# A change to a kernel

A Trainium2 kernel in raw Bass. Each change is traced through the code before it is run; then its result is given, and at the end why.

## The inputs

From the reference program:

~~~python
D_MODEL = 1024
BATCH = 1
SEQ = 1024
DEPTH = 1
CHUNK = 64
HG_HEADS = 4
HG_DK = 128
HG_DV = 128
HG_QK_W = HG_HEADS * HG_DK
HG_V_W = HG_HEADS * HG_DV
ATT_HEADS = 8
ATT_KV_HEADS = 2
ATT_GROUP = ATT_HEADS // ATT_KV_HEADS
ATT_DH = 64
ATT_Q_W = ATT_HEADS * ATT_DH
ATT_KV_W = ATT_KV_HEADS * ATT_DH
WINDOW = 128
WINDOW_CHUNKS = WINDOW // CHUNK
MIX_W = HG_V_W + ATT_Q_W
IN_WIDTHS = (HG_QK_W, HG_QK_W, HG_V_W, HG_V_W, ATT_Q_W, ATT_KV_W, ATT_KV_W)
IN_DIM = sum(IN_WIDTHS)
IN_SPLITS = tuple(sum(IN_WIDTHS[:i + 1]) for i in range(len(IN_WIDTHS) - 1))
N_BUCKETS = 32
MAX_DISTANCE = 128
N_GROUPS = 4
EXPERTS_PER_GROUP = 8
N_EXPERTS = N_GROUPS * EXPERTS_PER_GROUP
TOP_K = 2
D_EXPERT = 512
EXPERT_BLOCK = 256
ALPHA = (2.0 * DEPTH) ** 0.25
BETA = (8.0 * DEPTH) ** -0.25
EPS = 1e-5
kernel_name = "hybrid_hgrn2_swa_sink_hmoe_block"
_drawn_inputs = setup_inputs
def setup_inputs(seed: int = 0) -> dict:
    key = jax.random.key(seed)
    ks = jax.random.split(key, 24)
    L, D = DEPTH, D_MODEL
    def nrm(k, shape, scale):
        return jax.random.normal(k, shape, jnp.float32) * scale
    col_scale = jnp.concatenate([
        jnp.ones((2 * HG_QK_W,), jnp.float32), jnp.full((HG_V_W,), BETA, jnp.float32),
        jnp.ones((HG_V_W + ATT_Q_W + ATT_KV_W,), jnp.float32), jnp.full((ATT_KV_W,), BETA, jnp.float32)])
    return {
        "x": nrm(ks[0], (BATCH, SEQ, D), 1.0),
        "c": nrm(ks[1], (BATCH, D), 1.0),
        "w_in": nrm(ks[2], (L, D, IN_DIM), D ** -0.5) * col_scale,
        "b_in": nrm(ks[3], (L, IN_DIM), 0.02),
        "w_out": nrm(ks[4], (L, MIX_W, D), MIX_W ** -0.5) * BETA,
        "hg_lower": nrm(ks[5], (L + 1, HG_QK_W), 1.0),
        "hg_norm": 1.0 + nrm(ks[6], (L, HG_DV), 0.02),
        "attn_sinks": nrm(ks[7], (L, ATT_HEADS), 0.5),
        "rel_bias": nrm(ks[8], (N_BUCKETS, ATT_HEADS), 0.5),
        "ada_w": nrm(ks[9], (L, D, 6 * D), 0.5 * D ** -0.5),
        "ada_b": nrm(ks[10], (L, 6 * D), 0.02),
        "ln1_g": 1.0 + nrm(ks[11], (L, D), 0.02),
        "ln1_b": nrm(ks[12], (L, D), 0.02),
        "ln2_g": 1.0 + nrm(ks[13], (L, D), 0.02),
        "ln2_b": nrm(ks[14], (L, D), 0.02),
        "w_group": nrm(ks[15], (L, D, N_GROUPS), D ** -0.5),
        "b_group": nrm(ks[16], (L, N_GROUPS), 0.01),
        "w_sub": nrm(ks[17], (L, D, N_EXPERTS), D ** -0.5),
        "b_sub": nrm(ks[18], (L, N_EXPERTS), 0.01),
        "w1": nrm(ks[19], (L, N_EXPERTS, D, D_EXPERT), D ** -0.5),
        "w3": nrm(ks[20], (L, N_EXPERTS, D, D_EXPERT), D ** -0.5) * BETA,
        "w2": nrm(ks[21], (L, N_EXPERTS, D_EXPERT, D), D_EXPERT ** -0.5) * BETA,
    }
def setup_inputs(seed=0):
    import zlib
    import numpy as np
    out = dict(_drawn_inputs(seed))
    spreads = {}
    factors = {'b_in': 8.0,
     'hg_lower': 8.0,
     'hg_norm': 38.069,
     'attn_sinks': 64.0,
     'rel_bias': 8.0,
     'ada_b': 7.154,
     'ln1_g': 7.925,
     'ln1_b': 8.016,
     'ln2_g': 7.618,
     'ln2_b': 7.876,
     'b_group': 64.0,
     'b_sub': 64.0,
     'w_group': 5.041,
     'w_sub': 5.306,
     'w1': 4.964,
     'w3': 4.593,
     'w2': 4.613}
    for name, (base, spread) in spreads.items():
        noise = np.random.default_rng([zlib.crc32(name.encode()), seed]).standard_normal(out[name].shape)
        drawn = base * np.exp(spread * noise) if base else spread * noise
        out[name] = __import__('jax').numpy.asarray(drawn.astype(out[name].dtype))
    for name, factor in factors.items():
        out[name] = (out[name] * factor).astype(out[name].dtype)
    return out
~~~

## The kernel

This version passes the check below. Parts that the changes do not touch are left out, as marked.

~~~python
from contextlib import ExitStack
import numpy as np
import concourse.bass as bass
from concourse import mybir
P = 128
D = 1024
T = 1024
KD = D // P
NT = T // P
CHUNK = 64
HEADS = 4
HALF = 512
UNITS = HEADS * 2
LEVELS = [32, 16, 8, 4, 2, 1]
AH = 8
KVH = 2
GRP = 4
DH = 64
BAND = 192
# ... lines 20 to 29 left out
SLOT = 4096
OUTS = [((1, 1024, 1024), "float32")]
def block_kernel(nc, x, c, w_in, b_in_row, b_in_cols, w_out, hg_lower_cols, hg_norm, attn_sinks, rel_bias,
# ... lines 33 to 37 left out
    with ctx:
        def sb(name, shape, dt=f32):
            return ctx.enter_context(nc.sbuf_tensor(name, shape, dt))
        def sem(name):
            return ctx.enter_context(nc.semaphore(name))
        ring = sb("ring", [P, 6 * SLOT])
        hx = sb("hx", [P, NT * D])
        area = sb("area", [P, 17792])
# ... lines 46 to 55 left out
        def slot(s):
            return ring[:, s * SLOT:(s + 1) * SLOT]
        mixT = ring[:, 4 * SLOT:6 * SLOT].rearrange("p (m t) -> p m t", m=8)
        hT = hx[:, :].rearrange("p (k t) -> p k t", k=KD)
        x2 = hx[:, :].rearrange("p (t d) -> p t d", t=NT)
        ident, tri = cf[:, 0:128], cf[:, 128:256]
        iota48, thresholds = cf[:, 256:304], cf[:, 304:312]
        cut = [0]
        def part(n):
            cut[0] += n
            assert cut[0] <= 17792, cut[0]
            return area[:, cut[0] - n:cut[0]]
        vtok = part(NT * 640).rearrange("p (t v) -> p t v", t=NT)
        kT = part(T)
        bias = part(AH * BAND).rearrange("p (h k) -> p h k", h=AH)
        sa_all = [part(64 + GRP * BAND) for _ in range(2)]
        ptp = part(GRP * CHUNK)
        pto = part(GRP * P)
        hg0 = cut[0]
        sg, fbuf, bcum, kbuf, score, qdec, kdec = (part(HALF) for _ in range(7))
        qbuf = [part(HALF) for _ in range(2)]
# ... lines 77 to 83 stand in the diff
        acc = [part(HALF) for _ in range(2)]
        adarow = part(2048)
# ... lines 86 to 92 stand in the diff
        gt1 = part(D)
        g1, b1 = part(D), part(D)
        xr = [part(D) for _ in range(2)]
        rbuf = [part(D) for _ in range(2)]
# ... lines 97 to 102 left out
        before = part(9 * NE).rearrange("p (t e) -> p t e", t=9)
# ... lines 104 to 107 left out
        cut[0] = 0
# ... lines 109 to 135 left out
        norm, eps = bit(1), bit(1)
        rel_src = bit(AH)
        carry = bit(P)
# ... lines 139 to 141 left out
        eblast = bit(8)
# ... lines 143 to 166 left out
        def bank(b, n=1):
            return ps[:, b * 512:(b + n) * 512]
        diffs_d = nc.dram_tensor("diffs_d", [P, AH, DIFFS], f32).ap()
        gates_d = nc.dram_tensor("gates_d", [2, D], f32).ap()
# ... lines 171 to 177 stand in the diff
        xn_ready, xt_done, xt_evac = sem("xn_ready"), sem("xt_done"), sem("xt_evac")
        ada_summed, mod_done, mod_read, row_out = sem("ada_summed"), sem("mod_done"), sem("mod_read"), sem("row_out")
        lowexp = sem("lowexp")
        rel_rows, trep_done, trep_read, diffs_out, bias_in, bias_ready = (
            sem("rel_rows"), sem("trep_done"), sem("trep_read"), sem("diffs_out"), sem("bias_in"), sem("bias_ready"))
# ... lines 183 to 188 stand in the diff
        s_done, s_shift, p_exp, p_ready, pt_done, pt_evac, o_done, o_evac, sa_read = (sem(n) for n in (
            "s_done", "s_shift", "p_exp", "p_ready", "pt_done", "pt_evac", "o_done", "o_evac", "sa_read"))
        f_ready, lf_ready, scanned, e_in, e_out, x_ready, gram_done, gram_read = (sem(n) for n in (
            "f_ready", "lf_ready", "scanned", "e_in", "e_out", "x_ready", "gram_done", "gram_read"))
        dec_out, kd_in, kd_out, kd_ready, kdt_done, kdt_evac, u_done, st_ready, ho_done, sq_ready, ms_done, head_out = (
            sem(n) for n in ("dec_out", "kd_in", "kd_out", "kd_ready", "kdt_done", "kdt_evac", "u_done", "st_ready",
                             "ho_done", "sq_ready", "ms_done", "head_out"))
        mix_done, mix_read, xr_in, r_in, n2_ready, n2_out, t2_done, t2_evac, rt_done, rt_read = (
            sem("mix_done"), sem("mix_read"), [sem("xr_in0"), sem("xr_in1")], sem("r_in"), sem("n2_ready"),
            [sem("n2_out0"), sem("n2_out1")], sem("t2_done"), sem("t2_evac"), sem("rt_done"), sem("rt_read"))
        rexp_in, rexp_out, onehots, ranked, addr_ready, table_out, scattered, table_in, plan_ready = (sem(n) for n in (
            "rexp_in", "rexp_out", "onehots", "ranked", "addr_ready", "table_out", "scattered", "table_in", "plan_ready"))
        w1_in, w3_in, w2_in = ([sem(f"{n}_in{b}") for b in range(2)] for n in ("w1", "w3", "w2"))
        pick_ready = sem("pick_ready")
        xg_in = [sem(f"xg_in{b}") for b in range(2)]
        xg_t, xT_evac, g_done, u2_done, silu_out, hid_ready, ht_done, ht_evac, y_done, y_act, y_dve = (sem(n) for n in (
            "xg_t", "xT_evac", "g_done", "u2_done", "silu_out", "hid_ready", "ht_done", "ht_evac", "y_done",
            "y_act", "y_dve"))
        y_out = [sem(f"y_out{b}") for b in range(2)]
        ya_in, yb_in = [sem("ya_in0"), sem("ya_in1")], [sem("yb_in0"), sem("yb_in1")]
# ... lines 209 to 217 stand in the diff
        Z_ALL = Z0 + 3 * UNITS
        def arrived(eng, name):
            s, n = place[name]
            eng.wait_ge(piece_in[s], 16 * n)
        def view(name, n=512):
            return slot(place[name][0])[:, 0:KD * n].rearrange("p (k f) -> p k f", k=KD)
# ... lines 224 to 227 left out
        def _(sp):
            def load(name, src, dst):
                s, n = place[name]
                sp.dma_start(dst, src).then_inc(piece_in[s], 16)
            def load_ada(n):
                load(f"ada{n}", ada_v[:, :, n * 512:(n + 1) * 512], view(f"ada{n}"))
            def load_z(name, n=512):
                load(name, w_in_v[:, :, W_COL[name]:W_COL[name] + n], view(name, n))
# ... lines 236 to 257 stand in the diff
                rows = w_out[0, 512 + g * 256:768 + g * 256, :].rearrange("(j p) n -> p j n", p=DH)
                sp.dma_start(wo1[g * DH:(g + 1) * DH, :, :], rows).then_inc(piece_in[0], 16)
            sp.wait_ge(plan_ready, 1)
            pairs = sp.value_load(npi[0:1, 0:1], min_val=1, max_val=MAX_BLOCKS // 2)
            with sp.Fori(0, pairs) as i:
                for b in range(2):
                    j = i * 2 + b
                    e = sp.value_load(ebi[0:1, bass.ds(j, 1)], min_val=0, max_val=NE - 1)
                    sp.wait_ge(g_done, j + 1)
                    sp.dma_start(slot(3 * b), w1[0][bass.ds(e, 1)].rearrange("o (p k) f -> (o p) (k f)", p=P)).then_inc(w1_in[b], 16)
                    sp.wait_ge(u2_done, j + 1)
                    sp.dma_start(slot(3 * b + 1), w3[0][bass.ds(e, 1)].rearrange("o (p k) f -> (o p) (k f)", p=P)).then_inc(w3_in[b], 16)
                    sp.wait_ge(y_done, j * 2 + 1)
                    sp.dma_start(slot(3 * b + 2), w2[0][bass.ds(e, 1)].rearrange("o (p k) f -> (o p) (k f)", p=P)).then_inc(w2_in[b], 16)
# ... lines 272 to 336 left out
        def _(act):
            n_link = [0]
            def link(ins):
                n_link[0] += 1
                ins.then_inc(a_chain, 1)
                act.wait_ge(a_chain, n_link[0])
# ... lines 343 to 352 left out
            def sigmoid(z, col, dst, sem_out):
                act.wait_ge(z_done, z + 1)
                nc.scalar.activation(dst, bank(z % 2), ACT.Exp, bias=nbcols[:, col:col + 1], scale=-1.0).then_inc(z_act, 1)
                act.wait_ge(z_act, z + 1)
                link(nc.scalar.activation(dst, dst, ACT.Ln, bias=ones[:, 0:1]))
                nc.scalar.activation(dst, dst, ACT.Exp, scale=-1.0).then_inc(sem_out, 1)
# ... lines 359 to 366 left out
                act.dma_start(adac[:, kind, :], ada_b[0, kind * D:(kind + 1) * D].rearrange("(p k) -> p k", p=P)).then_inc(cols_in, 16)
            act.dma_start(bcols, b_in_cols).then_inc(cols_in, 16)
            act.dma_start(lowc, hg_lower_cols.rearrange("p (r h) -> p r h", r=2)).then_inc(cols_in, 16)
            act.dma_start(norm, hg_norm[0].rearrange("(p o) -> p o", o=1)).then_inc(cols_in, 16)
            act.dma_start(sink, attn_sinks.broadcast_to([P, AH])).then_inc(rows_in, 16)
            act.dma_start(vrow, b_in_row.broadcast_to([P, 640])).then_inc(rows_in, 16)
            act.dma_start(rel_src[0:32], rel_bias).then_inc(rows_in, 16)
            for i, kind in enumerate((2, 5)):
                act.dma_start(adarow[0:1, i * D:(i + 1) * D], ada_b[0:1, kind * D:(kind + 1) * D]).then_inc(rows_in, 16)
            act.wait_ge(cols_in, 16 * 8)
            act.wait_ge(set_up, 4)
# ... lines 378 to 381 left out
            nc.scalar.activation(ecols[:, 0, :], ecols[:, 0, :], ACT.Exp, scale=-1.0).then_inc(cond_e, 1)
            act.wait_ge(lowexp, 1)
            nc.scalar.activation(lowc, lowc, ACT.Exp).then_inc(lowexp, 1)
# ... lines 385 to 396 left out
            for z in range(Z0):
                act.wait_ge(z_done, z + 1)
                half = z % 2
# ... lines 400 to 402 left out
            def attn_exp(n):
                act.wait_ge(s_shift, n + 1)
                lo = CHUNK if n < 2 else 0
                v = sa_all[n % 2][:, 64:].rearrange("p (h k) -> p h k", h=GRP)[:, :, lo:]
                nc.scalar.activation(v, v, ACT.Exp)
                nc.scalar.activation(esink[:, n % 2, :], esink[:, n % 2, :], ACT.Exp).then_inc(p_exp, 1)
            def attn_evac(n):
                i, g = n // 2, n % 2
                act.wait_ge(pt_done, n + 1)
                last = nc.scalar.activation(pto, bank(4), ACT.Copy)
                if i:
                    last = nc.scalar.activation(ptp[CHUNK:P, :], bank(5)[CHUNK:P, 0:GRP * CHUNK], ACT.Copy)
                last.then_inc(pt_evac, 1)
            def attn_out(n):
                i, g = n // 2, n % 2
                act.wait_ge(o_done, n + 1)
                nc.scalar.activation(mixT[g * DH:(g + 1) * DH, 4:8, i * P:(i + 1) * P],
                                     bank(4)[g * DH:(g + 1) * DH, :].rearrange("p (j t) -> p j t", j=GRP),
                                     ACT.Copy).then_inc(o_evac, 1)
# ... lines 422 to 428 stand in the diff
                dst = (sg, qbuf[period % 2], mixT[:, h, half * HALF:(half + 1) * HALF])[which]
# ... lines 430 to 473 stand in the diff
                act.dma_start(dst, src.broadcast_to([P, D])).then_inc(r_in, 16)
            for t in range(2):
# ... lines 476 to 478 left out
            act.dma_start(br[:, 0:NG], b_group.broadcast_to([P, NG])).then_inc(r_in, 16)
            act.dma_start(br[:, NG:36], b_sub.broadcast_to([P, NE])).then_inc(r_in, 16)
# ... lines 481 to 534 left out
        def _(dve):
            n_link = [0]
            def link(ins):
                n_link[0] += 1
                ins.then_inc(v_chain, 1)
                dve.wait_ge(v_chain, n_link[0])
# ... lines 541 to 559 left out
            def ada_sum(n):
                arrived(dve, f"ada{n}")
                if n >= 2:
                    dve.wait_ge(mod_done, n - 1)
                a, w = acc[n % 2], view(f"ada{n}")
                link(V.tensor_scalar(a, w[:, 0, :], cond[:, 0:1], None, ALU.mult))
                for k in range(1, KD):
                    ins = V.scalar_tensor_tensor(a, w[:, k, :], cond[:, k:k + 1], a, ALU.mult, ALU.add)
                    if k < KD - 1:
                        link(ins)
                ins.then_inc(ada_summed, 1)
# ... lines 571 to 602 left out
            V.scalar_tensor_tensor(modc[:, 1, :], bank(2)[:, KD:2 * KD], 1.0, adac[:, 1, :], ALU.add, ALU.add).then_inc(mod_read, 1)
            dve.wait_ge(mod_read, 1)
            evac_x(NT - 2)
            evac_x(NT - 1)
            dve.wait_ge(xv_evac, NT)
            for k in range(4, KD):
                ins = V.tensor_scalar(hT[:, k, :], hT[:, k, :], modc[:, 1, k:k + 1], modc[:, 0, k:k + 1], ALU.mult, ALU.add)
            ins.then_inc(h_ready, 1)
            dve.wait_ge(rows_in, 16 * 5)
            dve.wait_ge(consts_in, 16 * 4)
            V.tensor_copy(masks[:], wide_masks)
            V.tensor_copy(relb[0:32, :].rearrange("b (h m) -> b h m", h=AH),
                          rel_src[0:32, :, None].broadcast_to([32, AH, P])).then_inc(rel_rows, 1)
            for h in range(AH):
                dve.wait_ge(trep_done, h + 1)
                V.tensor_copy(trep[:, h, :], bank(h % 2)[:, 0:DIFFS]).then_inc(trep_read, 1)
            dve.wait_ge(bias_in, 16)
# ... lines 620 to 634 stand in the diff
            V.scalar_tensor_tensor(modc[:, 4, :], bank(2)[:, 4 * KD:5 * KD], 1.0, adac[:, 4, :], ALU.add, ALU.add).then_inc(mod_read, 1)
            dve.wait_ge(sa_clear, 1)
            dve.wait_ge(bias_ready, 1)
            def attn_shift(n):
# ... lines 639 to 645 left out
                V.scalar_tensor_tensor(v, src, DH ** -0.5, bias[:, g * GRP:(g + 1) * GRP, lo:], ALU.mult, ALU.add).then_inc(sa_read, 1)
# ... lines 647 to 651 left out
            def attn_divide(n):
                i = n // 2
                lo = CHUNK if i == 0 else 0
                v = sa_all[n % 2][:, 64:].rearrange("p (h k) -> p h k", h=GRP)[:, :, lo:]
                dve.wait_ge(p_exp, n + 1)
                link(V.tensor_reduce(sums[:, n % 2, :], v, AX.X, ALU.add))
                link(V.tensor_tensor(sums[:, n % 2, :], sums[:, n % 2, :], esink[:, n % 2, :], ALU.add))
                link(V.reciprocal(rden[:, n % 2, :], sums[:, n % 2, :]))
                V.tensor_tensor(v, v, rden[:, n % 2, :, None].broadcast_to([P, GRP, BAND - lo]), ALU.mult).then_inc(p_ready, 1)
# ... lines 661 to 663 left out
            def level_exponent(u, lv):
                w = LEVELS[lv]
                lo, hi = halves(bcum, w)
                elo, ehi = halves(ebuf[lv % 2], w)
                ref = lo[:, :, w - 1:w].broadcast_to([P, HALF // (2 * w), w])
                if lv == 1:
                    dve.wait_ge(scanned, u + 1)
                V.tensor_tensor(elo, ref, lo, ALU.subtract)
                V.tensor_tensor(ehi, hi, ref, ALU.subtract).then_inc(e_in, 1)
            def level_factors(u, lv):
                w = LEVELS[lv]
                klo, _ = halves(kbuf, w)
                _, qhi = halves(qbuf[u % 2], w)
                elo, ehi = halves(ebuf[lv % 2], w)
                xlo, xhi = halves(xbuf[lv % 2], w)
                dve.wait_ge(e_out, 6 * u + lv + 1)
                if lv >= 2:
                    dve.wait_ge(gram_done, 7 * u + lv)
                V.tensor_tensor(xlo, klo, elo, ALU.mult)
# ... lines 683 to 691 stand in the diff
                    V.copy_predicated(sc, masks[:, None, s * P:(s + 1) * P].broadcast_to([P, 4, P]), g).then_inc(gram_read, 1)
            def gate_z(n):
                z, ph, phalf = Z0 + n, n // 6, (n // 3) % 2
                dst = qbuf[phalf] if n % 3 == 1 else mixT[:, ph, phalf * HALF:(phalf + 1) * HALF]
# ... lines 696 to 713 stand in the diff
                        dve.wait_ge(lf_ready, u + 1)
                        V.tensor_tensor_scan(bcum, keep[:], ebuf[1], 0.0, ALU.mult, ALU.add).then_inc(scanned, 1)
                        dve.wait_ge(scanned, u + 1)
                        level_exponent(u, 0)
                        b3 = bcum.rearrange("p (c s) -> p c s", s=CHUNK)
                        V.tensor_tensor(kdec.rearrange("p (c s) -> p c s", s=CHUNK),
                                        b3[:, :, CHUNK - 1:CHUNK].broadcast_to([P, 8, CHUNK]), b3, ALU.subtract).then_inc(kd_in, 1)
                        dve.wait_ge(f_ready, u + 1)
                        level_exponent(u, 1)
                        dve.wait_ge(dec_out, u + 1)
# ... lines 724 to 764 stand in the diff
            for t in range(NT):
                dve.wait_ge(mix_done, t + 1)
# ... lines 767 to 887 left out
        def _(pe):
            M = nc.tensor.matmul
# ... lines 890 to 900 left out
            def reduce_mod(n):
                pe.wait_ge(ada_summed, n + 1)
                kind, half = n // 2, n % 2
# ... lines 904 to 917 left out
            for t in range(4):
                transpose_x(t)
            for n in range(4):
                reduce_mod(n)
                transpose_x(n + 4)
            pe.wait_ge(rows_in, 16 * 5)
            pe.wait_ge(rel_rows, 1)
            for h in range(AH):
# ... lines 926 to 946 stand in the diff
                    turn = z - 2 - Z0
                    if turn >= 1:
                        pe.wait_ge(z_dve, 2 * (turn // 3) + turn % 3)
            def z_steps(z, stationary, half, ks):
                for k in ks:
                    last = M(bank(z % 2), lhsT=stationary[:, k], rhs=hT[:, k, half * HALF:(half + 1) * HALF],
                             start=(k == 0), stop=(k == KD - 1))
                if ks[-1] == KD - 1:
# ... lines 955 to 967 stand in the diff
            def attn_scores(n):
                i, g = n // 2, n % 2
                pe.wait_ge(z_act, Z0)
                if n:
                    pe.wait_ge(sa_read, n)
                base, lo = g * DH, (CHUNK if i == 0 else 0)
                for j in range(GRP):
                    last = M(bank(2, 2)[:, j * 256 + lo:j * 256 + BAND],
                             lhsT=mixT[base:base + DH, 4 + j, i * P:(i + 1) * P],
                             rhs=kT[base:base + DH, i * P - CHUNK + lo:(i + 1) * P], start=True, stop=True)
                last.then_inc(s_done, 1)
            def attn_transpose(n):
                i, g = n // 2, n % 2
                pe.wait_ge(p_ready, n + 1)
                if n:
                    pe.wait_ge(o_evac, n)
# ... lines 984 to 986 left out
                if i:
                    for j in range(GRP):
                        last = nc.tensor.transpose(bank(5)[:, j * CHUNK:(j + 1) * CHUNK], p[0:CHUNK, j * BAND:j * BAND + P],
                                                   ident[0:CHUNK, 0:CHUNK])
                last.then_inc(pt_done, 1)
# ... lines 992 to 997 stand in the diff
                if i:
                    last = M(o.rearrange("p (j t) -> p j t", j=GRP)[:, :, 0:CHUNK],
                             lhsT=vtok[CHUNK:P, i - 1, 512 + base:512 + base + DH],
                             rhs=ptp[CHUNK:P, :].rearrange("p (j t) -> p j t", j=GRP), start=False, stop=True)
                last.then_inc(o_done, 1)
            def gram(u, s):
                a, b = (kbuf, qbuf[u % 2]) if s == 0 else (xbuf[(s - 1) % 2],) * 2
                if s == 0:
                    pe.wait_ge(f_ready, u + 1)
                    pe.wait_ge(z_dve, 2 * u + 1)
                else:
                    pe.wait_ge(x_ready, 6 * u + s)
# ... lines 1010 to 1039 stand in the diff
                      skip_group_check=True)
                    for cc in (2 * i, 2 * i + 1):
                        last = M(bank(6)[:, cc * CHUNK:(cc + 1) * CHUNK], lhsT=state[:, cc, :], rhs=qdec[:, cc * CHUNK:(cc + 1) * CHUNK],
# ... lines 1043 to 1086 stand in the diff
                    pe.wait_ge(t2_evac, t)
                transposes(rbuf[t % 2], bank(4, 2), KD, KD).then_inc(t2_done, 1)
                pe.wait_ge(t2_evac, t + 1)
# ... lines 1090 to 1175 left out
    order = np.arange(w_in.shape[2])
# ... lines 1177 to 1196 left out
~~~

## The check

Each version is built for the chip and then run in the instruction-level simulator with its race detector on. The run must end, and the outputs must be finite and agree with the reference within bounds. A version can fail by a data race, a semaphore race, a deadlock, NaN or inf, wrong values, a read of memory that it has not written, or a refusal by the build. The simulator fills memory that was never written with NaN and refuses most reads of bytes that still belong to an earlier tile.

## Change 1, to the kernel above

~~~diff
--- before.py
+++ after.py
@@ -77,7 +77,7 @@
         ebuf = [part(HALF) for _ in range(2)]
         xbuf = [part(HALF) for _ in range(2)]
         state = part(8 * P).rearrange("p (c v) -> p c v", c=8)
-        kdT, sq, rms = xbuf[0], ebuf[0], ebuf[1]
+        kdT, sq, rms = sa_all[0][:, 0:HALF], sa_all[1][:, 0:HALF], pto
         cut[0] = hg0
         xin = [part(D) for _ in range(2)]
         xn = [part(D) for _ in range(2)]
@@ -86,7 +86,7 @@
         trep = area[:, 0:AH * DIFFS].rearrange("p (h m) -> p h m", h=AH)
         wide_masks = area[:, 3072:3072 + 7 * P].bitcast(i32)
         relb = kT
-        vrow = sa_all[0][:, 0:640]
+        vrow = state.rearrange("p c v -> p (c v)")[:, 0:640]
         onehot = sa_all[1][:, 0:DIFFS]
         rowbuf = pto
         cut[0] = 0
@@ -171,7 +171,7 @@
         n2_d = nc.dram_tensor("n2_d", [T, D], f32).ap()
         table_d = nc.dram_tensor("table_d", [P * COLS, 1], i32).ap()
         y_d = nc.dram_tensor("y_d", [(MAX_BLOCKS + 4) * P, D], f32).ap()
-        piece_in = [sem(f"piece_in{s}") for s in range(4)]
+        piece_in = [sem(f"piece_in{s}") for s in range(5)]
         consts_in, cols_in, rows_in, x_in = sem("consts_in"), sem("cols_in"), sem("rows_in"), [sem("x_in0"), sem("x_in1")]
         set_up, filled = sem("set_up"), sem("filled")
         cond_e, cond_ready = sem("cond_e"), sem("cond_ready")
@@ -183,6 +183,7 @@
         v_done, v_evac = sem("v_done"), sem("v_evac")
         z_done, z_act, z_dve, z_sig, q_dec = (sem(n) for n in ("z_done", "z_act", "z_dve", "z_sig", "q_dec"))
         var_ready, rstd_ready, rms_ready = sem("var_ready"), sem("rstd_ready"), sem("rms_ready")
+        o_scaled = sem("o_scaled")
         h_ready, xv_evac = sem("h_ready"), sem("xv_evac")
         blocks_out, spare_out = sem("blocks_out"), sem("spare_out")
         row_ready, sa_clear = sem("row_ready"), sem("sa_clear")
@@ -209,9 +210,8 @@
         ys_read, fin_ready, fin_out = sem("ys_read"), sem("fin_ready"), [sem("fin_out0"), sem("fin_out1")]
         fin_rows = sem("fin_rows")
         v_chain, a_chain, p_chain = sem("v_chain"), sem("a_chain"), sem("p_chain")
-        held = {0: ["ada0", "hi", "hf", "wo1"], 1: ["ada1", "kv", "hq"],
-                2: ["ada2", "ada4", "ada6", "ada8", "ada10", "aq", "wo0"],
-                3: ["ada3", "ada5", "ada7", "ada9", "ada11", "hg"]}
+        held = {0: ["ada0", "kv", "hf", "wo1"], 1: ["ada1", "aq", "hq"], 2: ["ada2", "hi", "hg"],
+                3: ["ada3", "ada4", "ada6", "ada8", "ada10", "wo0"], 4: ["ada5", "ada7", "ada9", "ada11"]}
         place = {n: (s, i + 1) for s, names in held.items() for i, n in enumerate(names)}
         W_COL = {"hq": 0, "hf": 512, "hi": 1024, "hg": 1536, "aq": 2048, "kv": 2560}
         Z0 = 10
@@ -236,22 +236,24 @@
             for n in range(4):
                 load_ada(n)
             sp.wait_ge(ada_summed, 1)
+            load_z("kv", 256)
+            sp.wait_ge(ada_summed, 2)
+            load_z("aq")
+            sp.wait_ge(ada_summed, 3)
             load_z("hi")
-            sp.wait_ge(ada_summed, 2)
-            load_z("kv", 256)
-            for n in range(4, 12):
+            sp.wait_ge(ada_summed, 4)
+            load_ada(4)
+            load_ada(5)
+            for n in range(6, 12):
                 sp.wait_ge(ada_summed, n - 1)
                 load_ada(n)
+            sp.wait_ge(z_done, Z0)
+            load_z("hq")
             sp.wait_ge(v_done, NT)
             load_z("hf")
+            load_z("hg")
             sp.wait_ge(ada_summed, 11)
-            load_z("aq")
-            sp.wait_ge(z_done, 2)
-            load_z("hq")
-            sp.wait_ge(ada_summed, 12)
-            load_z("hg")
-            sp.wait_ge(z_done, Z0)
-            load("wo0", w_out[0, 0:512, :].rearrange("(m p) n -> p m n", p=P), slot(2).rearrange("p (m n) -> p m n", m=4))
+            load("wo0", w_out[0, 0:512, :].rearrange("(m p) n -> p m n", p=P), slot(3).rearrange("p (m n) -> p m n", m=4))
             sp.wait_ge(z_done, Z_ALL - 2)
             wo1 = slot(0).rearrange("p (m n) -> p m n", m=4)
             for g in range(KVH):
@@ -422,7 +424,6 @@
             def exp_level(u, lv):
                 act.wait_ge(e_in, 6 * u + lv + 1)
                 nc.scalar.activation(ebuf[lv % 2], ebuf[lv % 2], ACT.Exp).then_inc(e_out, 1)
-            act.wait_ge(row_out, 16 * 4)
             def gate_z(n):
                 period, which = n // 3, n % 3
                 h, half = period // 2, period % 2
@@ -430,44 +431,56 @@
                 if which == 0 and period:
                     act.wait_ge(f_ready, period)
                 if which == 1 and period >= 2:
-                    act.wait_ge(head_out, period - 1)
+                    act.wait_ge(gram_read, 7 * (period - 1))
                 sigmoid(Z0 + n, (4, 0, 12)[which] + h, dst, z_sig)
+            act.wait_ge(row_out, 16 * 4)
+            for n in range(16):
+                attn_exp(n)
+                if n >= 2:
+                    attn_evac(n - 2)
+                    attn_out(n - 2)
+            for n in (14, 15):
+                attn_evac(n)
+                attn_out(n)
+            def rms_root(u):
+                act.wait_ge(ms_done, u + 1)
+                link(nc.scalar.activation(rms, bank(7), ACT.Ln, bias=eps))
+                nc.scalar.activation(rms, rms, ACT.Exp, scale=-0.5).then_inc(rms_ready, 1)
             for period in range(UNITS + 1):
                 u = period - 1
                 for part3 in range(3):
                     n = 3 * period + part3
                     if 1 <= n <= 3 * UNITS:
                         gate_z(n - 1)
-                    if n < 16:
-                        attn_exp(n)
-                    if 0 <= n - 2 < 16:
-                        attn_evac(n - 2)
-                    if u >= 0:
-                        if part3 == 0:
-                            act.wait_ge(f_ready, u + 1)
-                            nc.scalar.activation(ebuf[1], fbuf, ACT.Ln).then_inc(lf_ready, 1)
-                            act.wait_ge(scanned, u + 1)
-                            nc.scalar.activation(qdec, bcum, ACT.Exp)
-                            nc.scalar.activation(eblast, bcum.rearrange("p (c s) -> p c s", s=CHUNK)[:, :, CHUNK - 1:CHUNK].rearrange("p c o -> p (c o)"),
-                                                 ACT.Exp).then_inc(dec_out, 1)
-                            exp_level(u, 0)
-                            act.wait_ge(kd_in, u + 1)
-                            nc.scalar.activation(kdec, kdec, ACT.Exp).then_inc(kd_out, 1)
-                            for lv in (1, 2, 3):
-                                exp_level(u, lv)
-                        elif part3 == 1:
-                            for lv in (4, 5):
-                                exp_level(u, lv)
-                            act.wait_ge(kdt_done, u + 1)
-                            nc.scalar.activation(kdT, bank(7), ACT.Copy).then_inc(kdt_evac, 1)
-                        else:
-                            act.wait_ge(ho_done, u + 1)
-                            nc.scalar.activation(sq, bank(6), ACT.Square).then_inc(sq_ready, 1)
-                            act.wait_ge(ms_done, u + 1)
-                            link(nc.scalar.activation(rms, bank(7), ACT.Ln, bias=eps))
-                            nc.scalar.activation(rms, rms, ACT.Exp, scale=-0.5).then_inc(rms_ready, 1)
-                    if 0 <= n - 2 < 16:
-                        attn_out(n - 2)
+                    if u < 0:
+                        continue
+                    if part3 == 0:
+                        act.wait_ge(f_ready, u + 1)
+                        nc.scalar.activation(ebuf[1], fbuf, ACT.Ln).then_inc(lf_ready, 1)
+                        act.wait_ge(scanned, u + 1)
+                        if u:
+                            act.wait_ge(ho_done, u)
+                            act.wait_ge(st_ready, u)
+                        nc.scalar.activation(qdec, bcum, ACT.Exp)
+                        nc.scalar.activation(eblast, bcum.rearrange("p (c s) -> p c s", s=CHUNK)[:, :, CHUNK - 1:CHUNK].rearrange("p c o -> p (c o)"),
+                                             ACT.Exp).then_inc(dec_out, 1)
+                        exp_level(u, 0)
+                        act.wait_ge(kd_in, u + 1)
+                        nc.scalar.activation(kdec, kdec, ACT.Exp).then_inc(kd_out, 1)
+                        exp_level(u, 1)
+                        if u:
+                            rms_root(u - 1)
+                        for lv in (2, 3):
+                            exp_level(u, lv)
+                        act.wait_ge(kdt_done, u + 1)
+                        nc.scalar.activation(kdT, bank(2), ACT.Copy).then_inc(kdt_evac, 1)
+                    elif part3 == 1:
+                        for lv in (4, 5):
+                            exp_level(u, lv)
+                    else:
+                        act.wait_ge(ho_done, u + 1)
+                        nc.scalar.activation(sq, bank(6), ACT.Square).then_inc(sq_ready, 1)
+            rms_root(UNITS - 1)
             act.wait_ge(head_out, UNITS)
             act.wait_ge(row_out, 16 * 4)
             for dst, src in ((gt1, gates_d[0:1, :]), (g1, ln1_g), (b1, ln1_b)):
@@ -620,15 +633,11 @@
             V.memset(bias[0:CHUNK, :, P:BAND], NEG)
             V.memset(bias[CHUNK:P, :, 0:CHUNK], NEG).then_inc(bias_ready, 1)
             row = 0
-            for i in range(NT):
-                ada_sum(4 + i)
-                dve.wait_ge(v_done, i + 1)
-                V.tensor_tensor(vtok[:, i, 0:512], bank(i % 2), vrow[:, 0:512], ALU.add)
-                V.tensor_tensor(vtok[:, i, 512:640], bank(4 + i % 2)[:, 0:128], vrow[:, 512:640], ALU.add).then_inc(v_evac, 1)
-                if 4 + i in (4, 5, 10, 11):
+            for n in range(4, 12):
+                ada_sum(n)
+                if n in (4, 5, 10, 11):
                     take_row(row)
                     row += 1
-            dve.wait_ge(v_evac, NT)
             V.memset(sa_all[0][:, 0:64], 0.0)
             V.memset(sa_all[1][:, 0:64], 0.0).then_inc(sa_clear, 1)
             V.scalar_tensor_tensor(modc[:, 3, :], bank(2)[:, 3 * KD:4 * KD], 0.0, adac[:, 3, :], ALU.add, ALU.add)
@@ -683,9 +692,11 @@
                 V.tensor_tensor(xhi, qhi, ehi, ALU.mult).then_inc(x_ready, 1)
             def take_gram(u, s):
                 dve.wait_ge(gram_done, 7 * u + s + 1)
-                g = bank(6 + s % 2).rearrange("p (i t) -> p i t", i=4)
+                g = bank(4 + s % 2).rearrange("p (i t) -> p i t", i=4)
                 sc = score.rearrange("p (i t) -> p i t", i=4)
                 if s == 0:
+                    if u:
+                        dve.wait_ge(ho_done, u)
                     V.tensor_tensor(sc, g, ident[:, None, :].broadcast_to([P, 4, P]), ALU.mult).then_inc(gram_read, 1)
                 else:
                     dve.wait_ge(gram_read, 7 * u + s)
@@ -696,18 +707,46 @@
                 col = (0 if n % 3 == 1 else 12) + ph
                 dve.wait_ge(z_sig, n + 1)
                 V.scalar_tensor_tensor(dst, bank(z % 2), bcols[:, col:col + 1], dst, ALU.add, ALU.mult).then_inc(z_dve, 1)
+            for i in range(NT):
+                attn_shift(2 * i)
+                if i:
+                    attn_divide(2 * i - 1)
+                attn_shift(2 * i + 1)
+                attn_divide(2 * i)
+                dve.wait_ge(v_done, i + 1)
+                V.tensor_tensor(vtok[:, i, 0:512], bank(i % 2), vrow[:, 0:512], ALU.add)
+                V.tensor_tensor(vtok[:, i, 512:640], bank(6 + i % 2)[:, 0:128], vrow[:, 512:640], ALU.add).then_inc(v_evac, 1)
+            attn_divide(15)
+            def head_norm(u):
+                dve.wait_ge(rms_ready, u + 1)
+                dve.wait_ge(z_dve, 2 * u + 2)
+                g = mixT[:, u // 2, (u % 2) * HALF:(u % 2 + 1) * HALF]
+                V.tensor_tensor(rms, rms, bank(6), ALU.mult).then_inc(o_scaled, 1)
+                dve.wait_ge(o_scaled, u + 1)
+                V.scalar_tensor_tensor(g, g, norm[:, 0:1], rms, ALU.mult, ALU.mult).then_inc(head_out, 1)
+            def carry_states(u):
+                dve.wait_ge(u_done, u + 1)
+                if u:
+                    dve.wait_ge(ho_done, u)
+                upd = bank(2, 2).rearrange("p (o c v) -> p c o v", o=2, c=4)
+                if u % 2 == 0:
+                    link(V.memset(state[:, 0, :], 0.0))
+                else:
+                    link(V.tensor_copy(state[:, 0, :], carry))
+                for cc in range(7):
+                    link(V.scalar_tensor_tensor(state[:, cc + 1, :], state[:, cc, :], eblast[:, cc:cc + 1], upd[:, cc // 2, cc % 2, :], ALU.mult, ALU.add))
+                V.scalar_tensor_tensor(carry, state[:, 7, :], eblast[:, 7:8], upd[:, 3, 1, :], ALU.mult, ALU.add).then_inc(st_ready, 1)
+                dve.wait_ge(st_ready, u + 1)
             for period in range(UNITS + 1):
                 u = period - 1
-                h, half = u // 2, u % 2
+                h = u // 2
                 for part3 in range(3):
                     n = 3 * period + part3
-                    if n < 16:
-                        attn_shift(n)
                     if 1 <= n <= 3 * UNITS and (n - 1) % 3:
                         gate_z(n - 1)
-                    if 0 <= n - 1 < 16:
-                        attn_divide(n - 1)
-                    if u >= 0 and part3 == 0:
+                    if u < 0:
+                        continue
+                    if part3 == 0:
                         dve.wait_ge(z_sig, 3 * u + 1)
                         link(V.tensor_scalar(fbuf, sg, oml[:, h:h + 1], lb[:, h:h + 1], ALU.mult, ALU.add))
                         V.tensor_scalar(kbuf, fbuf, -1.0, 1.0, ALU.mult, ALU.add).then_inc(f_ready, 1)
@@ -724,41 +763,34 @@
                         dve.wait_ge(z_dve, 2 * u + 1)
                         V.tensor_tensor(qdec, qdec, qbuf[u % 2], ALU.mult).then_inc(q_dec, 1)
                         level_factors(u, 0)
+                        dve.wait_ge(kd_out, u + 1)
+                        V.tensor_tensor(kdec, kdec, kbuf, ALU.mult).then_inc(kd_ready, 1)
                         take_gram(u, 0)
                         dve.wait_ge(x_ready, 6 * u + 1)
                         level_exponent(u, 2)
-                        dve.wait_ge(kd_out, u + 1)
-                        V.tensor_tensor(kdec, kdec, kbuf, ALU.mult).then_inc(kd_ready, 1)
                         level_factors(u, 1)
+                        if u:
+                            head_norm(u - 1)
                         take_gram(u, 1)
                         dve.wait_ge(x_ready, 6 * u + 2)
                         level_exponent(u, 3)
                         level_factors(u, 2)
                         take_gram(u, 2)
-                    if u >= 0 and part3 == 1:
-                        for lv in (4, 5):
-                            dve.wait_ge(x_ready, 6 * u + lv - 1)
-                            level_exponent(u, lv)
-                            level_factors(u, lv - 1)
-                            take_gram(u, lv - 1)
+                    elif part3 == 1:
+                        dve.wait_ge(x_ready, 6 * u + 3)
+                        level_exponent(u, 4)
+                        level_factors(u, 3)
+                        take_gram(u, 3)
+                        dve.wait_ge(x_ready, 6 * u + 4)
+                        level_exponent(u, 5)
+                        carry_states(u)
+                        level_factors(u, 4)
+                        take_gram(u, 4)
                         level_factors(u, 5)
                         take_gram(u, 5)
+                    else:
                         take_gram(u, 6)
-                    if u >= 0 and part3 == 2:
-                        dve.wait_ge(u_done, u + 1)
-                        upd = bank(6, 2).rearrange("p (o c v) -> p c o v", o=2, c=4)
-                        if half == 0:
-                            link(V.memset(state[:, 0, :], 0.0))
-                        else:
-                            link(V.tensor_copy(state[:, 0, :], carry))
-                        for cc in range(7):
-                            link(V.scalar_tensor_tensor(state[:, cc + 1, :], state[:, cc, :], eblast[:, cc:cc + 1], upd[:, cc // 2, cc % 2, :], ALU.mult, ALU.add))
-                        V.scalar_tensor_tensor(carry, state[:, 7, :], eblast[:, 7:8], upd[:, 3, 1, :], ALU.mult, ALU.add).then_inc(st_ready, 1)
-                        dve.wait_ge(rms_ready, u + 1)
-                        dve.wait_ge(z_dve, 2 * u + 2)
-                        g = mixT[:, h, half * HALF:(half + 1) * HALF]
-                        link(V.tensor_tensor(rms, rms, bank(6), ALU.mult))
-                        V.scalar_tensor_tensor(g, g, norm[:, 0:1], rms, ALU.mult, ALU.mult).then_inc(head_out, 1)
+            head_norm(UNITS - 1)
             V.memset(before[:, 0, :], 0.0)
             V.memset(gpad, -3.0e38)
             dve.wait_ge(r_in, 16 * 7)
@@ -926,21 +958,8 @@
                 if h >= 2:
                     pe.wait_ge(trep_read, h - 1)
                 M(bank(h % 2)[:, 0:DIFFS], lhsT=relb[0:32, h * P:(h + 1) * P], rhs=onehot[0:32, :], start=True, stop=True).then_inc(trep_done, 1)
-            arrived(pe, "hi")
-            arrived(pe, "kv")
             pe.wait_ge(h_ready, 2)
             pe.wait_ge(trep_read, AH)
-            for i in range(NT):
-                if i >= 2:
-                    pe.wait_ge(v_evac, i - 1)
-                for k in range(KD):
-                    M(bank(i % 2), lhsT=hT[:, k, i * P:(i + 1) * P], rhs=view("hi")[:, k, :], start=(k == 0), stop=(k == KD - 1))
-                for k in range(KD):
-                    last = M(bank(4 + i % 2)[:, 0:P], lhsT=hT[:, k, i * P:(i + 1) * P], rhs=view("kv", 256)[:, k, P:2 * P],
-                             start=(k == 0), stop=(k == KD - 1))
-                last.then_inc(v_done, 1)
-                reduce_mod(4 + i)
-            pe.wait_ge(v_evac, NT)
             def z_free(z):
                 if z >= 2:
                     pe.wait_ge(z_act, z - 1)
@@ -955,13 +974,14 @@
                     last.then_inc(z_done, 1)
             for z in range(Z0):
                 z_free(z)
-                if z < 2:
-                    st = view("kv", 256)[:, :, 0:P]
-                else:
-                    if z == 2:
-                        arrived(pe, "aq")
-                    st = view("aq")[:, :, (z - 2) // 2 * P:((z - 2) // 2 + 1) * P]
+                if z == 0:
+                    arrived(pe, "kv")
+                if z == 2:
+                    arrived(pe, "aq")
+                st = view("kv", 256)[:, :, 0:P] if z < 2 else view("aq")[:, :, (z - 2) // 2 * P:((z - 2) // 2 + 1) * P]
                 z_steps(z, st, z % 2, list(range(KD)))
+                if z >= 2:
+                    reduce_mod(z + 2)
             pe.wait_ge(bias_ready, 1)
             pe.wait_ge(mod_read, 2)
             pe.wait_ge(row_ready, 4)
@@ -992,6 +1012,7 @@
             def attn_values(n):
                 i, g = n // 2, n % 2
                 pe.wait_ge(pt_evac, n + 1)
+                pe.wait_ge(v_evac, i + 1)
                 base = g * DH
                 o = bank(4)[base:base + DH, :]
                 last = M(o, lhsT=vtok[:, i, 512 + base:512 + base + DH], rhs=pto, start=True, stop=(i == 0))
@@ -1010,30 +1031,33 @@
                 if s >= 2:
                     pe.wait_ge(gram_read, 7 * u + s - 1)
                 elif u:
-                    pe.wait_ge(head_out, u)
+                    pe.wait_ge(gram_read, 7 * u)
                 for i in range(4):
-                    last = M(bank(6 + s % 2)[:, i * P:(i + 1) * P], lhsT=a[:, i * P:(i + 1) * P], rhs=b[:, i * P:(i + 1) * P],
+                    last = M(bank(4 + s % 2)[:, i * P:(i + 1) * P], lhsT=a[:, i * P:(i + 1) * P], rhs=b[:, i * P:(i + 1) * P],
                              start=True, stop=True)
                 last.then_inc(gram_done, 1)
             def decayed_keys(u):
                 pe.wait_ge(kd_ready, u + 1)
-                pe.wait_ge(gram_read, 7 * u + 6)
+                if u:
+                    pe.wait_ge(st_ready, u)
                 for i in range(4):
-                    last = nc.tensor.transpose(bank(7)[:, i * P:(i + 1) * P], kdec[:, i * P:(i + 1) * P], ident)
+                    last = nc.tensor.transpose(bank(2)[:, i * P:(i + 1) * P], kdec[:, i * P:(i + 1) * P], ident)
                 last.then_inc(kdt_done, 1)
             def state_updates(u):
                 h, half = u // 2, u % 2
                 pe.wait_ge(kdt_evac, u + 1)
-                pe.wait_ge(gram_read, 7 * u + 7)
                 for cc in range(8):
                     i, r = cc // 2, (cc % 2) * CHUNK
-                    last = M(bank(6 + cc % 2)[:, i * P:(i + 1) * P], lhsT=kdT[r:r + CHUNK, i * P:(i + 1) * P],
+                    last = M(bank(2 + cc % 2)[:, i * P:(i + 1) * P], lhsT=kdT[r:r + CHUNK, i * P:(i + 1) * P],
                              rhs=vtok[r:r + CHUNK, half * 4 + i, h * P:(h + 1) * P], start=True, stop=True)
                 last.then_inc(u_done, 1)
             def head_product(u):
                 h, half = u // 2, u % 2
                 pe.wait_ge(st_ready, u + 1)
                 pe.wait_ge(q_dec, u + 1)
+                pe.wait_ge(gram_read, 7 * u + 7)
+                if u:
+                    pe.wait_ge(head_out, u)
                 for i in range(4):
                     o = bank(6)[:, i * P:(i + 1) * P]
                     M(o, lhsT=vtok[:, half * 4 + i, h * P:(h + 1) * P], rhs=score[:, i * P:(i + 1) * P], start=True, stop=False,
@@ -1043,44 +1067,67 @@
                                  start=False, stop=True, skip_group_check=True)
                 last.then_inc(ho_done, 1)
             def mean_square(u):
+                if u:
+                    pe.wait_ge(rms_ready, u)
                 pe.wait_ge(sq_ready, u + 1)
                 M(bank(7), lhsT=mean[:], rhs=sq, start=True, stop=True).then_inc(ms_done, 1)
+            arrived(pe, "hi")
+            for i in range(NT):
+                for step in range(2):
+                    n = 2 * i + step
+                    attn_scores(n)
+                    if i:
+                        attn_transpose(n - 2)
+                    if step == 0 and i >= 2:
+                        pe.wait_ge(v_evac, i - 1)
+                    for k in range(4 * step, 4 * step + 4):
+                        M(bank(i % 2), lhsT=hT[:, k, i * P:(i + 1) * P], rhs=view("hi")[:, k, :], start=(k == 0), stop=(k == KD - 1))
+                    if step:
+                        for k in range(KD):
+                            last = M(bank(6 + i % 2)[:, 0:P], lhsT=hT[:, k, i * P:(i + 1) * P], rhs=view("kv", 256)[:, k, P:2 * P],
+                                     start=(k == 0), stop=(k == KD - 1))
+                        last.then_inc(v_done, 1)
+                    if i:
+                        attn_values(n - 2)
+            for n in (14, 15):
+                attn_transpose(n)
+                attn_values(n)
+            pe.wait_ge(v_evac, NT)
+            pe.wait_ge(o_evac, 16)
             for name in ("hf", "hq", "hg"):
                 arrived(pe, name)
             for period in range(UNITS + 1):
                 u = period - 1
                 for part3 in range(3):
-                    n = 3 * period + part3
-                    z = Z0 + n
-                    if n < 16:
-                        attn_scores(n)
-                    if 0 <= n - 2 < 16:
-                        attn_transpose(n - 2)
+                    z = Z0 + 3 * period + part3
                     if period < UNITS:
                         z_free(z)
                         st = view(("hf", "hq", "hg")[part3])[:, :, (period // 2) * P:(period // 2 + 1) * P]
                     for quarter in range(4):
                         if period < UNITS:
                             z_steps(z, st, period % 2, [2 * quarter, 2 * quarter + 1])
-                        if u >= 0:
-                            step = 4 * part3 + quarter
-                            if step < 7:
-                                gram(u, step)
-                            elif step == 7:
-                                decayed_keys(u)
-                            elif step == 8:
-                                state_updates(u)
-                            elif step == 10:
-                                head_product(u)
-                            elif step == 11:
-                                mean_square(u)
-                        if quarter == 3 and 0 <= n - 2 < 16:
-                            attn_values(n - 2)
+                        if u < 0:
+                            continue
+                        step = 4 * part3 + quarter
+                        if step in (0, 1, 2):
+                            gram(u, step)
+                        elif step == 3:
+                            decayed_keys(u)
+                        elif step == 4:
+                            gram(u, 3)
+                        elif step == 5:
+                            state_updates(u)
+                        elif step in (6, 7, 8):
+                            gram(u, step - 2)
+                        elif step == 10:
+                            head_product(u)
+                        elif step == 11:
+                            mean_square(u)
             pe.wait_ge(head_out, UNITS)
             pe.wait_ge(o_evac, 16)
             arrived(pe, "wo0")
             pe.wait_ge(piece_in[0], 16 * 5)
-            wo = [slot(s).rearrange("p (m n) -> p m n", m=4) for s in (2, 0)]
+            wo = [slot(s).rearrange("p (m n) -> p m n", m=4) for s in (3, 0)]
             def route(t):
                 pe.wait_ge(n2_ready, t + 1)
                 if t:
~~~

### Trace

1. Diff in order.
 - `kdT, sq, rms` move to `sa_all[0]`, `sa_all[1]`, `pto`; `vrow` moves from `sa_all[0]` to the first 640 columns of `state`.
 - `piece_in` gains index 4; `o_scaled` is new; `held` is redistributed, and ada5, 7, 9, 11 go to slot 4.
 - SP load order and its waits change; wo0 goes to slot 3.
 - ACT: the `row_out` wait moves; attention exp, evacuation and output become one loop of 16; `rms_root` runs a period late; the kdT copy reads bank 2; the qbuf wait becomes `gram_read`.
 - DVE: `vtok` evacuation moves into an attention loop; grams use banks 4/5, state updates 2/3; `head_norm` and `carry_states` are split out.
 - PE: the V projection (banks 0/1, 6/7) moves beside attention; `reduce_mod(4..11)` moves into the z loop; gram, transpose and state steps are reordered.

2. Layout of `area` in columns. vtok 8*640=5120; kT 1024 gives 6144; bias 8*192=1536 gives 7680; sa_all 2*(64+768)=1664 gives 9344; ptp 256 gives 9600; pto 512 gives 10112. So `hg0`=10112. Seven HALF buffers take 3584, to 13696; qbuf 1024, to 14720; ebuf 1024, to 15744; xbuf 1024, to 16768; `state = part(8 * P)` 1024, to 17792. That equals the assert's limit of 17792, so the space fits and the sum confirms the layout.

3. The second use of the region begins at `cut[0] = hg0`. xin 2048, to 12160; xn 2048, to 14208; `acc` 1024, to 15232; `adarow = part(2048)` spans 15232..17280. Is the new `vrow` clear of these? `vrow = state...[:, 0:640]` spans 16768..17408. The two intersect in columns 16768..17280, which are adarow columns 1536..2047. The old `vrow` in `sa_all[0]` (7680..8512) lay far from adarow.

4. Do both have live data on a common partition? `act.dma_start(vrow, b_in_row.broadcast_to([P, 640]))` writes all 128 partitions, partition 0 included. `act.dma_start(adarow[0:1, i * D:(i + 1) * D], ada_b[...])` with i=1 writes partition 0, columns 16256..17280. The common bytes are partition 0, columns 16768..17280, 512 fp32 values or 2048 bytes.

5. Are those writes ordered? The printed ACT lines issue vrow, rel_src, adarow i=0 and adarow i=1 consecutively, each with `.then_inc(rows_in, 16)`, and no wait stands between them; the first wait after them is on `cols_in`. The Trainium skill's DMA page states that DMAs through the same engine or queue are not ordered by it and that only a completion semaphore gives order. The diff adds no wait here. This is a write-after-write pair that nothing orders, met in the prologue on every schedule. Later waits for `rows_in` 16*5 cover both transfers but cannot order them against each other.

6. Would the bytes matter? vrow's first 512 columns are added to `vtok`, and adarow is the staged bias of kind 5 for the gate rows. With either winner, one consumer on partition 0 gets the other's data. The body of `take_row` is left out, yet the write collision itself needs no reader.

7. Does slot 4 collide with mixT? `mixT` covers slots 4 and 5, and slot 4 is heads m=0..3. The aq results go to m=4..7, as the scores read `mixT[base:..., 4 + j, ...]`, so they are in slot 5. ACT's first write to m=0 is gate 2, after `z_done` 13, while PE reaches those z only after `row_ready` 4 and hence after ada11's sum. This is ordered.

8. Ada reuse: ada4 goes over ada3 after `ada_summed` 4; ada6 waits 5 (ada4 summed); ada7 waits 6 (ada5 summed); ada11 waits 10 (ada9 summed). wo0 in slot 3 waits 11 (ada10 summed). hq over aq waits `z_done` 10, and hf over kv waits `v_done` 8. hg over hi waits the same `v_done` 8. All last readers are covered.

9. Is there a cycle between ada and z? `ada_sum(6)` waits `mod_done` 5, supplied by `reduce_mod(4)` at z=2; z=2 needs aq, loaded after `ada_summed` 2. At z=9 `reduce_mod(11)` needs ada11, which waits for `ada_summed` 10; that sum needs `mod_done` 8 from `reduce_mod(7)` at z=5. Progress holds.

10. Attention trips. At i=0 PE issues scores 0 and 1 and raises `v_done` 1; DVE shifts 0, shifts 1, divides 0, then evacuates V. At i=4, scores 8 need `sa_read` 8; transpose 6 needs `p_ready` 7, reached in DVE trip 3; values 6 need `v_evac` 4, also trip 3. Scores 9 need `sa_read` 9 and transpose 7 needs divide 7, which follows exp 7, already available. The tail: `attn_divide(15)` feeds transpose 15, and ACT's tail evacuates 14 and 15. No cycle shows here.

11. HGRN banks. Gram s=0 of u=1 waits `gram_read` 7; s=1 waits the same count, which covers bank 5's last read too. The kdT transpose in bank 2 waits `st_ready` u, so the updates in 2/3 were read; the state matmuls wait `kdt_evac`. Bank 6 waits `head_out` u. Bank 7 waits `rms_ready` u. `carry_states` waits `ho_done` u before rewriting state, and ACT waits `st_ready` u before rewriting eblast.

12. Delayed norm: for u=1, ACT runs `rms_root(0)` after level 1, with `ms_done` 1 from period 1's last step. DVE runs `head_norm(0)` after `level_factors(1, 1)`, and PE needs `head_out` 1 only at step 10. `o_scaled` orders the two DVE instructions through rms. This part closes.

13. Weighing: the semaphore chains traced give order and progress. The vrow/adarow collision is certain and precedes everything else. Wrong values would also follow, but the race detector should meet the two unordered DMA writes on partition 0 first. The forecast is a data race.

Verdict before the run: it fails with a data race (chance of passing: 4 in 100).

### Result

The version failed with a data race.

~~~text
RaceCondition: Single-core race (core 0)
WRITE(area) without proper synchronization with prior op WRITE(area) that updates rows_in to 32, but this WRITE only waited on rows_in >= 0. Both are SDMA packets (numbered per (queue, engine) ring, over the whole run, in the order their producers registered them): prior is packets on HWDGE queue of Activation (qActDynamicHW) engines 0,1,2,3,4,5,6,7,8,9,10,11,12,13,14,15 (#15 on engine 0); current is packets on HWDGE queue of Activation (qActDynamicHW) engines 0 (#18 on engine 0): same ring (engine 0), but no packet from #15 up to (not including) #18 carries DMB or WB, and a bit on the later p [cut]
Prior Instruction I-404 : ACT DMACopy out=[dt.float32@area_set+16768:[[17792, 128], [1, 640]]] in=[dt.float32@in_b_in_row_set:[[0, 128], [1, 640]]] queue=qActDynamicHW mode=Copy oob_is_err=True cce_op=AluOpType.bypass single_packet=False ant_dge_precooked=True  update:S[rows_in]+=16
Current Instruction I-407 : ACT DMACopy out=[dt.float32@area_set+16256:[[17792, 1], [1, 1024]]] in=[dt.float32@in_ada_b_set+5120:[[1024, 1], [1, 1024]]] queue=qActDynamicHW mode=Copy oob_is_err=True cce_op=AluOpType.bypass single_packet=False ant_dge_precooked=True  update:S[rows_in]+=16
~~~

## Trying a fix

Steps 3 to 5 found this: prior I-404 is the `vrow` load at column 16768, current I-407 the second `adarow` load at 16256, waiting on `rows_in` >= 0. `vrow` needs columns clear of the prologue and attention; `vtok[:, NT - 1, :]` is written last, elementwise from `vrow`.

~~~diff
--- before.py
+++ after.py
@@ -87,5 +87,5 @@
         wide_masks = area[:, 3072:3072 + 7 * P].bitcast(i32)
         relb = kT
-        vrow = state.rearrange("p c v -> p (c v)")[:, 0:640]
+        vrow = vtok[:, NT - 1, :]
         onehot = sa_all[1][:, 0:DIFFS]
         rowbuf = pto
~~~

The load now fills columns 4480 to 5119. `trep` ends by 4096, since `DIFFS` fits one bank, and `wide_masks` ends at 3968. Trips 0 to 6 write other rows of `vtok`; trip 7 adds in place, after chained waits in `attn_divide(14)`, and `attn_values` waits for `v_evac`. The area total is unchanged. The remaining risk is a second fault behind the first: left-out users of `area`, or the reordered HGRN steps, whose traced waits close. Chance of passing: 83 in 100.

The patched version passed the check.

The pass confirms that `vtok[:, NT - 1, :]` is clear of the other loads, and that trip 7 may add onto its own bias; the patched version was not run on a chip. It cures the fault by separating the bytes, adds no wait and keeps the change apart from the new place of `vrow`. It gives up only freedom of order: the trip that overwrites the bias has to stay last. No other printed place shows the slip.

## Why change 1 failed

The rule that decides the case is that two DMA writes to common bytes need the earlier one's completion awaited before the later one is issued; a shared queue and engine give no order between writes. Before the change, `vrow` lay in `sa_all[0]`, away from `adarow`. A chip could be harmed too: whichever write lands last destroys part of the other.

The trace in hindsight. Steps 3 to 5 decided it, and they hold; the layout sum in step 2 puts `state` where the message has its first write. Step 6 names the body of `take_row`, but the use of `adarow` stands in the left-out lines of `reduce_mod`; the collision does not need it. Step 10 also passes over left-out lines in `attn_shift`. The patched version keeps the traced attention, state and semaphore chains, so its pass settles the doubts of steps 7 to 12 for the simulator only. The wrong values expected in step 13 were never seen, since the detector stopped first.

To carry over. When a DMA destination is moved onto a buffer carved from a region with a second layout, add up the column ranges of both layouts and compare the destination with every transfer or instruction that may still use those bytes. Two loads that share bytes, on one queue or on several, need a completion wait between them, or bytes of their own. A wait gives order only: here the trips still read `vrow` after the prologue, so an `adarow` load that waited for it would still destroy its bias on partition 0, and in the order in which the loads are issued only separate bytes cure the fault.
